# A change to a kernel

A Trainium2 kernel in raw Bass. Each change is traced through the code before it is run; then its result is given, and at the end why.

## The inputs

From the reference program:

~~~python
D_MODEL = 2048
BATCH = 1
SEQ = 256
DEPTH = 1
DEC_BATCH = 8
DEC_SEQ = 4
PAST_LEN = 256
PAGE_SIZE = 128
N_HEADS = 16
N_KV_HEADS = 4
GROUP = N_HEADS // N_KV_HEADS
HEAD_DIM = 64
CMP_STRIDE = 16
CMP_LEN = 2 * CMP_STRIDE
SEL_LEN = 64
N_SEL = 16
WINDOW = 512
Q_BLOCK = 128
FORCE_BONUS = 1e3
N_BUCKETS = 32
MAX_DISTANCE = 128
D_RNN = 1024
N_RNN_BLOCKS = 16
RNN_BLOCK = D_RNN // N_RNN_BLOCKS
CONV_WIDTH = 4
LRU_C = 8.0
D_FF = ((8 * D_MODEL + 3 * 256 - 1) // (3 * 256)) * 256
ALPHA = (2.0 * DEPTH) ** 0.25
BETA = (8.0 * DEPTH) ** -0.25
Q_W = N_HEADS * HEAD_DIM
KV_W = 2 * N_KV_HEADS * HEAD_DIM
IN_SPLITS = (Q_W, KV_W, KV_W, KV_W, 3 * N_HEADS, D_RNN, D_RNN, 2 * D_MODEL)
N_IN = Q_W + 3 * KV_W + 3 * N_HEADS + 2 * D_RNN + 2 * D_MODEL
kernel_name = 'nsa_rglru_hybrid_step'
~~~

The reference program's inputs, by name, type and shape:

~~~text
x_prompt: float32 [1, 256, 2048]
x_sample: float32 [8, 4, 2048]
c_prompt: float32 [1, 2048]
c_sample: float32 [8, 2048]
cache_cmp_kv: float32 [1, 20, 128, 2, 4, 64]
cache_slc_kv: float32 [1, 20, 128, 2, 4, 64]
cache_win_kv: float32 [1, 8, 256, 2, 4, 64]
state_conv: float32 [1, 8, 3, 1024]
state_rnn_h: float32 [1, 8, 1024]
page_table: int32 [8, 2]
rel_bias: float32 [32, 16]
w_ada: float32 [1, 2048, 12288]
b_ada: float32 [1, 12288]
w_in: float32 [1, 2048, 8752]
b_in: float32 [1, 8752]
cmp_pos: float32 [1, 2, 32, 64]
cmp_w1: float32 [1, 2, 32, 64, 64]
cmp_w2: float32 [1, 2, 64, 64]
w_attn_o: float32 [1, 1024, 2048]
conv_w: float32 [1, 4, 1024]
conv_b: float32 [1, 1024]
lru_wa: float32 [1, 16, 64, 64]
lru_ba: float32 [1, 1024]
lru_wi: float32 [1, 16, 64, 64]
lru_bi: float32 [1, 1024]
lru_lambda: float32 [1, 1024]
w_rnn_o: float32 [1, 1024, 2048]
w_out: float32 [1, 2048, 2048]
w_ffn_in: float32 [1, 2048, 11264]
w_ffn_out: float32 [1, 5632, 2048]
ln_g: float32 [1, 2, 2048]
ln_b: float32 [1, 2, 2048]
~~~

## The kernel

This version passes the check below. Parts that the changes do not touch are left out, as marked.

~~~python
from contextlib import ExitStack
import concourse.bass as bass
from concourse import mybir
F32 = mybir.dt.float32
F32R = mybir.dt.float32r
I32 = mybir.dt.int32
ACT = mybir.ActivationFunctionType
ALU = mybir.AluOpType
AX = mybir.AxisListType
P = 128
D = 2048
DC = D // P
TP, DEC_B, DEC_S = 256, 8, 4
TS = DEC_B * DEC_S
T = TP + TS
# ... lines 16 to 18 left out
H, KVH, HD = 16, 4, 64
NP_ = 8
PAST, PAGE = 256, 128
STRIDE, CMP = 16, 32
CHUNKS = PAST // STRIDE
NCMP = CHUNKS - 1
DR = 1024
RC = DR // P
# ... lines 27 to 35 left out
UNIT = DC * P
# ... lines 37 to 41 left out
RV = 512
BZ = 384
NADA = 6 * DC
class Stage:
    def __init__(self, pattern, n, r0, g0, a0=0):
        self.n, self.r0, self.g0, self.a0, self.U = n, r0, g0, a0, len(pattern)
        self.G = [p for p, c in enumerate(pattern) if c == "G"]
        self.A = [p for p, c in enumerate(pattern) if c == "A"]
        assert (n == 1 or self.U % RAW_SLOTS == 0) and len(self.G) % 2 == 0
        self.r_end, self.g_end, self.a_end = r0 + n * self.U, g0 + n * len(self.G), a0 + n * len(self.A)
    def raw(self, i, pos):
        k = i * (self.U // RAW_SLOTS) + (self.r0 + pos) // RAW_SLOTS
        return (self.r0 + pos) % RAW_SLOTS, k
    def rawG(self, i, j):
        n = len(self.G)
# ... lines 57 to 75 stand in the diff
FOUT[0] = Stage("GGGG", 8, FIN[0].r_end, FIN[0].g_end)
FIN[1] = Stage("GGGG", 11, FOUT[0].r_end, FOUT[0].g_end)
FOUT[1] = Stage("GGGG", 8, FIN[1].r_end, FIN[1].g_end)
G1, SH2, SC2, G2 = range(4)
assert NEXT.a_end == NADA
O_FIN = [FIRST.g0, FIN[0].g_end + 16]
O_NEXT, O_REST = NEXT.g0, FIN[0].g0
O_FOUT = [FIN[0].g_end, FIN[0].g_end + 16 + 2 * HALF]
class Chain:
    def __init__(self, eng, sem):
        self.eng, self.sem, self.n, self.i, self.per = eng, sem, 0, None, 0
# ... lines 87 to 91 left out
    def mark(self, ins):
        ins.then_inc(self.sem, 1)
# ... lines 94 to 98 left out
    def wait(self, value):
        self.eng.wait_ge(self.sem, value)
    def __call__(self, ins):
        self.wait(self.mark(ins))
def build(nc, a, out):
    with ExitStack() as ctx:
        def sem(name):
            return ctx.enter_context(nc.semaphore(name))
# ... lines 107 to 110 left out
        relrow = dram("relrow", [H * RV])
# ... lines 112 to 114 left out
        whi = [sbuf(ctx, f"whi{e}", [P, UNIT], F32R) for e in range(2)]
        wlo = [sbuf(ctx, f"wlo{e}", [P, UNIT], F32R) for e in range(2)]
# ... lines 117 to 128 left out
        bank = [ctx.enter_context(nc.psum_tensor(f"bank{b}", [P, 512], F32)) for b in range(8)]
        pz = ExitStack()
        ohr = sbuf(pz, "ohr", [33, 4 + RV])
        rel1 = sbuf(pz, "rel1", [33, H])
        selt = sbuf(pz, "selt", [33, DEC_S, P])
# ... lines 134 to 146 left out
        biasS = sbuf(s1, "biasS", [P, PAST + DEC_S])
        biasCS = sbuf(s1, "biasCS", [P, NCMP])
        late = sbuf(s1, "late", [P, 2 * NCMP + 2 * DC])
        maskC = late[:, 0:2 * NCMP].rearrange("p (q n) -> p q n", q=2)
        btanh = late[:, 2 * NCMP:2 * NCMP + 2 * DC]
# ... lines 152 to 154 left out
        ptab = sbuf(s1, "ptab", [1, 2 * DEC_B], I32)
# ... lines 156 to 158 left out
        xt = sbuf(p0, "xt", [P, DC, T])
        xm = sbuf(p0, "xm", [P, 2, 2, T])
        cond = sbuf(p0, "cond", [P, DC, NSEQ])
        rrow = sbuf(p0, "rrow", [H, RV])
# ... lines 163 to 178 left out
        gb = sbuf(p1, "gb", [6 * NP_, 1])
        wad = sbuf(p1, "wad", [P, 2, RC, HD])
        sp = sbuf(p1, "sp", [P, 6, RC])
        early = sbuf(p1, "early", [P, NP_ + 12 + 10 * RC + 4 * RC * DEC_B])
# ... lines 183 to 211 left out
        ohi = sbuf(p3, "ohi", [P, NP_, T], F32R)
        olo = sbuf(p3, "olo", [P, NP_, T], F32R)
# ... lines 214 to 239 left out
        raw_in = [sem(f"raw_in{s}") for s in range(RAW_SLOTS)]
        raw_used = [sem(f"raw_used{s}") for s in range(RAW_SLOTS)]
        hi_done = sem("hi_done")
        unit_done = sem("unit_done")
        acc_free = [sem("acc_free0"), sem("acc_free1")]
        ada_cp = sem("ada_cp")
# ... lines 246 to 252 stand in the diff
        relrow_out = sem("relrow_out")
        mod_f, mod_hi, mod_lo = sem("mod_f"), sem("mod_hi"), sem("mod_lo")
        gate_t, gt_ok = sem("gate_t"), sem("gt_ok")
        g_out, g_in = sem("g_out"), sem("g_in")
        vt_mm, vt_ok = sem("vt_mm"), sem("vt_ok")
        rows_in, rows_cp, w1_in, cmp_mm, cmp_act = sem("rows_in"), sem("rows_cp"), [sem("w1k_in"), sem("w1v_in")], sem("cmp_mm"), sem("cmp_act")
        tail_cp, cmp_sum = sem("tail_cp"), sem("cmp_sum")
        w2_mm, kc_ok = sem("w2_mm"), sem("kc_ok")
        st_pre, st_conv = sem("st_pre"), sem("st_conv")
        conv_ok, rgate_mm, rg_act, q_ok, sq_ok, y_ok = (sem(n) for n in (
            "conv_ok", "rgate_mm", "rg_act", "q_ok", "sq_ok", "y_ok"))
        gy_ok, wc_ok = sem("gy_ok"), sem("wc_ok")
        bz_in, k_in, v_in, staged, scored, p_set = (sem(n) for n in (
            "bz_in", "k_in", "v_in", "staged", "scored", "p_set"))
        s_read, exped, p_ok, pt_mm, pt_act, pt_dve, pv_mm, o_ok = (sem(n) for n in (
            "s_read", "exped", "p_ok", "pt_mm", "pt_act", "pt_dve", "pv_mm", "o_ok"))
        mg_out, mgl_in = [sem("mg_out0"), sem("mg_out1")], [sem("mgl_in0"), sem("mgl_in1")]
        osp_hi, osp_lo, m_add, m_hi, m_ok = sem("osp_hi"), sem("osp_lo"), sem("m_add"), sem("m_hi"), sem("m_ok")
        z_ok, zs_add, ln_mean, ln_c, ln_sq, ln_var, ln_std, ln_n, ln_out = (sem(n) for n in (
            "z_ok", "zs_add", "ln_mean", "ln_c", "ln_sq", "ln_var", "ln_std", "ln_n", "ln_out"))
        ln_m0, sq_add, ln_d, ln_v, ln_r, ln_db, ln_rb = (sem(n) for n in (
            "ln_m0", "sq_add", "ln_d", "ln_v", "ln_r", "ln_db", "ln_rb"))
        z_pre, z_res, mod_p, ln_set, ln_bs, ln_pc, ln_pn = (sem(n) for n in (
            "z_pre", "z_res", "mod_p", "ln_set", "ln_bs", "ln_pc", "ln_pn"))
        h_hi, h_lo = sem("h_hi"), sem("h_lo")
        ln_last = sem("ln_last")
        stored, y_out = sem("stored"), sem("y_out")
        dve_c, pool_c, act_c = sem("dve_c"), sem("pool_c"), sem("act_c")
        def f32(ap):
            return ap.bitcast(F32)
        def split_hi(act, st_, i, j, size=UNIT):
            s, k = st_.rawG(i, j)
            e = (st_.g0 + j) % 2
            act.wait_ge(raw_in[s], k * 16 + 16)
            after(act, unit_done, st_.g(i, j) - 1)
            nc.scalar.copy(whi[e][:, 0:size], raw[:, s, 0:size]).then_inc(hi_done, 1)
        def split_lo(dve, st_, i, j, size=UNIT):
            s, k = st_.rawG(i, j)
            e = (st_.g0 + j) % 2
            dve.wait_ge(hi_done, st_.g(i, j) + 1)
            nc.vector.tensor_tensor(wlo[e][:, 0:size], raw[:, s, 0:size], f32(whi[e][:, 0:size]),
                                    ALU.subtract).then_inc(raw_used[s], 1)
# ... lines 295 to 298 left out
        def raw_of(n):
            if n < 16:
                return OUT.raw(n // 4, n % 4)
            return FIRST.raw(0, n - 16) if n < 20 else NEXT.raw(0, 0)
        last_user = {17: 12, 18: 13, 19: 14, 20: 15}
        def split_hi_n(act, n):
# ... lines 305 to 307 left out
            act.wait_ge(unit_done, OUT.g0 + user + 1)
# ... lines 309 to 323 left out
        def kv_written(eng):
            read_out(eng, KVS.g0, KVS.n - 1, 4, 3)
# ... lines 326 to 330 left out
        def grp(t, c0, n):
            return t[:, c0:c0 + n, TP:T].rearrange("p c (b s) -> p c b s", s=DEC_S)
        ORDER = (0, 1, 2, 6, 3, 4, 7, 5)
        def over(q):
            return z[:, 2 * q:2 * q + 2, :]
# ... lines 336 to 342 stand in the diff
        def _(sp):
            def load(st_, i, pos, first=False):
                s, k = st_.raw(i, pos)
                if not first:
                    sp.wait_ge(raw_used[s], k)
                if st_ in FOUT:
                    r = i * st_.U + (pos + st_.n * st_.U * FOUT.index(st_))
                    sp.dma_start(raw[:, s, 0:KUNIT], a["w_ffn_out_units"][r]).then_inc(raw_in[s], 16)
                else:
                    r0 = st_.r0 - (FOUT[0].n * FOUT[0].U if st_ is FIN[1] else 0)
                    r = i * st_.U + (r0 + pos)
                    sp.dma_start(raw[:, s], a["w_units"][r]).then_inc(raw_in[s], 16)
            sp.dma_start(cond[:], a["cond"]).then_inc(c_in, 16)
            for pos in range(INIT.U):
                if pos in INIT.A:
                    load(INIT, 0, pos, first=pos < RAW_SLOTS)
                else:
                    q = pos // 5
                    sp.dma_start(xt[:, 2 * q:2 * q + 2, :], a["x"][:, 2 * q:2 * q + 2, :]).then_inc(x_in, 16)
                    s, k = INIT.raw(0, pos)
                    sp.wait_ge(raw_used[s], k)
                    sp.dma_start(raw[:, s, 0:EARLY * 2 * P], a["w_units"][pos][:, 0:EARLY * 2 * P]).then_inc(raw_in[s], 16)
            for st_ in (QS, KVS, RNN, MRG, CMB, OUT, FIRST, NEXT, FIN[0], FOUT[0], FIN[1], FOUT[1]):
                if st_.n == 1:
# ... lines 367 to 369 left out
                with sp.Fori(0, st_.n) as i:
                    for pos in range(st_.U):
                        load(st_, i, pos)
            for n, q in enumerate(ORDER):
                if n < 7:
                    sp.wait_ge(ln_out, 2 * n + 2)
                else:
                    sp.wait_ge(ln_out, 15)
                    sp.wait_ge(ln_last, 1)
                sp.dma_start(out["y"][:, 2 * q:2 * q + 2, :], z[:, 2 * q:2 * q + 2, :]).then_inc(y_out, 16)
            sp.wait_ge(y_out, 16 * 8)
            sp.wait_ge(stored, 16 * 3)
        @block.gpsimd
        def _(pool):
# ... lines 384 to 386 left out
            for n, (dst, v) in enumerate(((condp, 0.0), (selt, 0.0), (rel1[32:33, :], 1.0),
                           (w2b, 0.0), (wcur, 0.0), (ones, 1.0 / D), (epst, EPS), (gs, 0.0))):
                one(pool.memset(dst if isinstance(dst, bass.AP) else dst[:], v), pool_set, n + 1)
            pool.wait_ge(bias_ok, 1)
            pool.dma_start(relrow.rearrange("(h y) -> h y", h=H), rrow[:]).then_inc(relrow_out, 16)
            pool.wait_ge(relrow_out, 16)
            pool.wait_ge(mod_lo, 8)
            for h in range(2):
                half = slice(64 * h, 64 * h + 64)
                pool.dma_start(w2b[half, :, half], a["cmp_w2"].rearrange("k d e -> d k e")).then_inc(w_in_s, 16)
                for w, name in enumerate(("lru_wa", "lru_wi")):
                    pool.dma_start(wad[half, w],
                                   a[name].rearrange("(c a) d e -> a d c e", a=2)[h]).then_inc(w_in_s, 16)
# ... lines 400 to 414 left out
            pool.wait_ge(b_in, SMALL)
            pool.wait_ge(unit_done, QS.g0 + 2)
# ... lines 417 to 420 left out
            pool.tensor_copy(gTs[:].rearrange("c (s b) -> c s b", s=DEC_S),
                             gT[:, TP:T].rearrange("c (b s) -> c s b", s=DEC_S)).then_inc(pool_c, 1)
# ... lines 423 to 454 left out
            pool.wait_ge(w_in_s, 16 * 6)
# ... lines 456 to 470 left out
            def load_keys(t):
# ... lines 472 to 474 left out
                pool.dma_start(ks[:, 1, :, 0:PAST], a["win_k"][t]).then_inc(k_in, 16)
# ... lines 476 to 499 left out
            for n in range(2 * DC):
                read_out(pool, MRG.g0, n // 4, 4, n % 4)
# ... lines 502 to 522 left out
            pool.dma_start(z[:], a["x"]).then_inc(z_in, 16)
# ... lines 524 to 527 left out
            for n, q in enumerate((6, 7)):
# ... lines 529 to 531 left out
                if n == 0:
                    pool.wait_ge(ln_bs, 2)
                pool.wait_ge(ln_pc, n + 1)
# ... lines 535 to 557 stand in the diff
                    pe.wait_ge(raw_in[s], k * 16 + 16)
                    for q in range(4):
                        ins = pe.matmul(bank[6][32 * q:32 * q + 32, :], condp[:, 4 * q + u % 4, :],
                                        raw[:, s, q * 512:(q + 1) * 512], start=u % 4 == 0, stop=u % 4 == 3)
                    ins.then_inc(raw_used[s], 1)
            def a_turn(q):
                pe.wait_ge(ada_cp, q + 1)
                for e in range(4):
                    ins = pe.matmul(bank[6][:, 16 * e:16 * e + NSEQ], adp[:, e, :], selq[:], start=True, stop=True)
                ins.then_inc(ada_t, 1)
            def a_part(st_, i, u):
                s, k = st_.raw(i, st_.A[u])
                n = st_.a0 + i * len(st_.A) + u - INIT.a_end
                group, kc = n // DC, n % DC
                pe.wait_ge(raw_in[s], k * 16 + 16)
                if kc == 0:
                    pe.wait_ge(ada_cp, 8 + group - 1) if group > 1 else pe.wait_ge(ada_out, 8)
                for q in range(4):
# ... lines 576 to 587 stand in the diff
                pe.wait_ge(mod_lo, q + 1)
                s, k = INIT.rawG(0, q)
                pe.wait_ge(raw_used[s], k + 1)
                wt = (whi[q % 2], wlo[q % 2])
                for u in range(EARLY):
                    for c in range(2):
# ... lines 594 to 630 stand in the diff
            ins.then_inc(gate_t, 1)
            kv_written(pe)
            for br in range(2):
# ... lines 634 to 642 left out
            def compress(kv):
                pe.wait_ge(w1_in[kv], 16)
                pe.wait_ge(w_in_s, 16 * 6)
# ... lines 646 to 650 left out
                after(pe, rg_act, (RNN.n - 1) * 2 * kv)
                rows = cmp_rows[:].rearrange("p r (k l n) -> p (r k) l n", k=2, l=STRIDE)
                for l in range(STRIDE):
                    for tap in range(2):
                        for h in range(2):
                            half = slice(64 * h, 64 * h + 64)
                            to = half if tap == 0 else slice(64 - 64 * h, 128 - 64 * h)
# ... lines 658 to 660 left out
            def compress_out(kv):
# ... lines 662 to 664 left out
                else:
                    for g2 in range(2):
                        cols_ = slice(g2 * P, (g2 + 1) * P)
# ... lines 668 to 670 left out
                            ins = pe.matmul(bank[4][64 * h:64 * h + NCMP, cols_], hv[:, g2, DEC_B, :], w2b[:, 1, :],
                                            start=True, stop=True)
                    ins.then_inc(w2_mm, 1)
# ... lines 674 to 680 stand in the diff
                        compress(kv)
                    if kv is not None and j == 1:
                        compress_out(kv)
# ... lines 684 to 693 left out
            for i in range(1, RNN.n - 1):
                recurrent(i)
            recurrent(RNN.n - 1, 1)
            pe.wait_ge(kc_ok, 3)
            def score(t):
                g2 = t // 4
                halves = [(h, slice(64 * h, 64 * h + 64)) for h in range(2)]
                for h, half in halves:
                    pe.matmul(bank[4 + h][:, 0:TP], qT[half, t, 0:P], kvT[half, 1:3, g2, 0:P], start=True, stop=True)
                for qt in range(2):
                    c0 = TP + NCMP * qt
                    for h, half in halves:
                        ins = pe.matmul(bank[4 + h][:, c0:c0 + NCMP], qT[half, t, qt * P:(qt + 1) * P], kcT[half, g2, DEC_B, :],
# ... lines 707 to 714 left out
                for br in range(2):
                    for g in range(KVH):
# ... lines 717 to 740 left out
            def weigh(t):
# ... lines 742 to 759 left out
                for g_ in range(2):
                    pair = [(g, bank[7][64 * (g % 2):64 * (g % 2) + 64, g_ * 16:g_ * 16 + 16], slice(64 * g, 64 * g + 64))
# ... lines 762 to 771 left out
            for n in range(2 * DC):
                b = (MRG.g0 + n) % 2
                pe.wait_ge(acc_free[b], (MRG.g0 + n) // 2)
                g_unit(MRG, n // 4, n % 4, DC, [(b, 0, *X, 0, True, True)])
                if n == 0:
                    group_turn(SH2)
                if n == 1:
                    pe.wait_ge(ada_out, 8 + SH2 + 1)
# ... lines 780 to 785 left out
            def merge(i):
                for j in range(4):
                    b = (CMB.g0 + j) % 2
                    pe.wait_ge(acc_free[b], i * 2 + (CMB.g0 + j) // 2)
                    ready = None
                    if i == 0 and j == 0:
                        def ready(kk):
# ... lines 793 to 799 stand in the diff
                pe.wait_ge(zs_add, 14 * n + 8)
                pe.matmul(bank[2][:, 0:T], ones[:], zsum[:], start=True, stop=True).then_inc(ln_mean, 1)
            def out_unit(n, ready=None):
# ... lines 803 to 806 left out
                three(w_of(n), DC, [(b, 0, *X, 0, True, True)], ready).then_inc(unit_done, 1)
            for n in range(16):
                out_unit(n, (lambda kk: pe.wait_ge(m_ok, kk + 1)) if n == 0 else None)
# ... lines 810 to 840 left out
            norm(0, lambda m: [a_part(FIRST, 0, u) for u in ((0,) if m == 0 else (1, 2, 3))])
            last = (FIRST.g0 + 3) % 2
# ... lines 843 to 846 left out
            pe.wait_ge(acc_free[last], (FIRST.g0 + 1 - last) // 2)
            for kk in range(DC):
                if kk % 2 == 0:
                    pe.wait_ge(mod_lo, 8 + kk // 2 + 1)
                for u in range(4):
                    ins = step(bank[first_bank[u]][:, 0:T], w_of(16 + u), slice(kk * P, (kk + 1) * P), X, kk,
                               kk == 0, kk == DC - 1)
                    if kk == DC - 1:
                        ins.then_inc(unit_done, 1)
            for i in range(NEXT.n):
                for j in range(4):
# ... lines 858 to 860 left out
                    if i == 0 and j == 0:
                        s, k = raw_of(20)
                        pe.wait_ge(raw_used[s], k + 1)
# ... lines 864 to 870 stand in the diff
                    for j in range(4):
                        b = (o0 + j) % 2
                        pe.wait_ge(acc_free[b], i * 2 + (o0 + j) // 2)
                        g_unit(FIN[half], i, j, DC, [(b, 0, *X, 0, True, True)])
# ... lines 875 to 877 left out
                def fout(i):
                    for j in range(4):
# ... lines 880 to 884 left out
                        g_unit(FOUT[half], i, j, KS, [(b, 0, hhi, hlo, KS * (j % 2), j % 2 == 0, j % 2 == 1)])
# ... lines 886 to 894 left out
                    with pe.Fori(5, FOUT[1].n) as i:
                        fout(i)
# ... lines 897 to 908 stand in the diff
                after(act, ada_t, i * (len(st_.A) // 4) + (st_.a0 // 4 + m))
                act.wait_ge(raw_used[s], k + 1)
# ... lines 911 to 915 left out
                nc.scalar.copy(adp[:].rearrange("p e n -> p (e n)"), bank[6 + group % 2][:]).then_inc(ada_cp, 1)
            def mod_high(n, tm, q, slot):
# ... lines 918 to 925 stand in the diff
                    nc.scalar.activation(sp[:, 1, :], sp[:, 0, :], ACT.Exp, scale=-1.0).then_inc(act_set, 1)
            split_hi(act, QS, 0, 0)
            for j in range(2):
                split_hi(act, QS, 0, j + 1)
                if j == 0:
                    act.wait_ge(unit_done, QS.g0 + 1)
                    nc.scalar.activation(gT[:], bank[0][0:48, 0:T], ACT.Sigmoid, bias=gb[:]).then_inc(acc_free[0], 1)
            with act.Fori(0, KVS.n) as i:
                for j in range(4):
                    split_hi(act, KVS, i, j + 1)
            group_copy(KVS, G1)
            def compress_act(kv):
# ... lines 938 to 943 left out
                dst = hk[:] if kv == 0 else hv[:].rearrange("p g s n -> p (g s n)")
                nc.scalar.activation(dst, hsum[:, 0:n], ACT.Silu, bias=hsum[:, n:n + 1]).then_inc(cmp_act, 1)
            def compress_copy(kv):
# ... lines 947 to 950 left out
                else:
                    nc.scalar.copy(vcs[:], bank[5][0:DEC_B * NCMP, 0:256])
                    for h in range(2):
                        rows = slice(64 * h, 64 * h + NCMP)
                        ins = nc.scalar.copy(vcp[rows, :], bank[4][rows, 0:256])
                    ins.then_inc(kc_ok, 1)
            act.wait_ge(dve_set, 3)
            def recurrent(i, kv=None):
                for j in range(4):
# ... lines 960 to 970 left out
                    if j % 2:
                        act.wait_ge(unit_done, RNN.g(i, j) + 1)
# ... lines 973 to 986 left out
                        nc.scalar.activation(av[:, 0:L], rg[:, 0:L], ACT.Exp, scale=sp[:, 5, bass.ds(c, 1)],
                                             bias=sp[:, 5, bass.ds(c, 1)]).then_inc(gy_ok, 1)
# ... lines 989 to 995 left out
            def merge_gate(n):
                b = (MRG.g0 + n) % 2
                act.wait_ge(unit_done, MRG.g0 + n + 1)
                after(act, mg_out[n % 2], 16 * (n // 2))
                nc.scalar.activation(mg[:, n % 2], bank[b][:, 0:T], ACT.Tanh, scale=0.5,
                                     bias=btanh[:, n:n + 1]).then_inc(acc_free[b], 1)
# ... lines 1002 to 1024 left out
            for n in range(2 * DC):
# ... lines 1026 to 1032 left out
                if n == 2 * DC - 1:
                    act.wait_ge(o_ok, 16)
                    for dst, src in ((ohi, qT), (yhi, yv)):
                        for q in range(4):
                            nc.scalar.copy(dst[:, 2 * q:2 * q + 2, :], src[:, 2 * q:2 * q + 2, :]).then_inc(osp_hi, 1)
            merge_gate(2 * DC - 1)
            with act.Fori(0, CMB.n) as i:
# ... lines 1040 to 1044 left out
                act.wait_ge(z_in, 16)
# ... lines 1046 to 1048 left out
            def squares(n, c):
                z0, c0, a0 = 32 * n, 8 * n, 7 * n
                def square(dst, c, size=2):
                    return nc.scalar.activation(dst, z[:, c:c + size, :], ACT.Square).then_inc(ln_sq, 1)
# ... lines 1053 to 1055 left out
                elif c == 10:
                    act.wait_ge(ln_c, c0 + 2)
                    square(sqsum[:], 0)
                    act.wait_ge(ln_c, c0 + 3)
                    square(sq[:, 0], 2)
                elif c == 11:
                    act.wait_ge(z_ok, z0 + 10)
                    square(sq[:, 1], 8)
                    act.wait_ge(ln_c, c0 + 5)
                    act.wait_ge(sq_add, a0 + 1)
                    square(sq[:, 0], 4)
                elif c == 12:
                    act.wait_ge(ln_c, c0 + 6)
# ... lines 1069 to 1106 left out
            for j in range(4):
                act.wait_ge(unit_done, FIRST.g0 + 4)
# ... lines 1109 to 1114 left out
            def fin_act(st_, o0, c0, i, last):
                for j in range(4):
# ... lines 1117 to 1119 left out
                    act.wait_ge(unit_done, st_.g(i, j) + 1)
# ... lines 1121 to 1130 left out
            for half in range(2):
                def fin(i, last):
                    fin_act(FIN[half], (O_REST, O_FIN[1])[half], (8, HALF)[half], i, last)
                def fout(i, last):
                    for j in range(4):
                        if last and j == 3:
                            if half == 0:
                                split_hi(act, FOUT[half], i, j + 1, UNIT)
                        else:
                            split_hi(act, FOUT[half], i, j + 1, KUNIT)
# ... lines 1141 to 1166 left out
                    nc.scalar.activation(z[:, c, :], z[:, c, :], ACT.Identity, scale=lnp[:, 1, 0, c:c + 1],
                                         bias=lnp[:, 1, 1, c:c + 1]).then_inc(ln_out, 1)
        @block.vector
# ... lines 1170 to 1175 stand in the diff
            gate1 = bada[:, 2 * DC:3 * DC]
            v.tensor_scalar(gate1, gate1, 1.0, None, ALU.add)
            rest = bada[:, 4 * DC:6 * DC]
            ch(v.tensor_scalar(rest, rest, 1.0, None, ALU.add))
            def a_out(q):
                dve.wait_ge(ada_t, q + 1)
                v.tensor_tensor(ada[:, bass.ds(q * 4, 4), :], bank[6][:, 0:64].rearrange("p (e s) -> p e s", e=4)[:, :, 0:NSEQ],
                                bc(bada[:, bass.ds(q * 4, 4)], NSEQ), ALU.add).then_inc(ada_out, 1)
            def group_out(group):
                dve.wait_ge(ada_t, 8 + group + 1)
                first = (2 + group) * DC
                v.tensor_tensor(ada[:, first:first + DC, :].rearrange("p (q e) s -> p e q s", e=4),
                                bank[4][:].rearrange("p (e q s) -> p e q s", e=4, q=4)[:, :, :, 0:NSEQ],
                                bc(bada[:, first:first + DC].rearrange("p (q e) -> p e q", e=4), NSEQ),
                                ALU.add).then_inc(ada_out, 1)
            def mod_full(n, src, tm, q, slot):
# ... lines 1192 to 1198 left out
                cols_ = src[:, bass.ds(q * 2, 2), TP:T].rearrange("p c (b s) -> p c b s", s=DEC_S)
                ch(v.tensor_tensor(new, cols_, bc(ada[:, bass.ds(scale, 2), 1:NSEQ], DEC_S), ALU.mult))
                v.tensor_tensor(new, new, bc(ada[:, bass.ds(shift, 2), 1:NSEQ], DEC_S), ALU.add).then_inc(mod_f, 1)
# ... lines 1202 to 1206 left out
            def softplus():
                lam = lrup[:, 3, :]
                ch(v.tensor_scalar(sp[:, 1, :], lam, -1.0, None, ALU.mult))
                v.tensor_tensor(sp[:, 0, :], lam, sp[:, 1, :], ALU.max).then_inc(dve_set, 1)
                dve.wait_ge(act_set, 1)
                e_, z_, z2, s_ = sp[:, 1, :], sp[:, 2, :], sp[:, 3, :], sp[:, 4, :]
# ... lines 1213 to 1219 left out
                ch(v.scalar_tensor_tensor(s_, s_, 1.0, z_, ALU.add, ALU.mult))
                ch(v.tensor_scalar(e_, lam, -1.0, 0.0, ALU.mult, ALU.max))
                ch(v.scalar_tensor_tensor(s_, s_, 2.0, e_, ALU.mult, ALU.add))
# ... lines 1223 to 1249 stand in the diff
            for u in range(EARLY):
                ins = v.tensor_scalar(qT[:, u, :], bank[EARLY_BANK[u]][:, 0:T], qb[:, u:u + 1], SCALE, ALU.add, ALU.mult)
                if u < 2:
                    ins.then_inc(acc_free[u], INIT.g_end // 2)
            for j in range(2):
                split_lo(dve, QS, 0, j + 1)
            dve.wait_ge(unit_done, QS.g0 + 2)
            v.tensor_scalar(qT[:, EARLY, :], bank[1][:, 0:T], qb[:, EARLY:EARLY + 1], SCALE, ALU.add, ALU.mult).then_inc(acc_free[1], 1)
            with dve.Fori(0, KVS.n) as i:
                for j in range(4):
                    b = (KVS.g0 + j) % 2
                    split_lo(dve, KVS, i, j + 1)
                    dve.wait_ge(unit_done, KVS.g(i, j) + 1)
# ... lines 1263 to 1270 left out
            def chain_rnn(c):
# ... lines 1272 to 1284 left out
                v.tensor_tensor(yv[:, bass.ds(c, 1), TP:T].squeeze(1).rearrange("p (b s) -> p b s", s=DEC_S), starts(th, 4),
                                gy[:, TP:T].rearrange("p (b s) -> p b s", s=DEC_S), ALU.mult).then_inc(y_ok, 1)
            def compress_sum(kv):
# ... lines 1288 to 1290 left out
                late = tail[:].rearrange("p (r n) -> p r n", n=CHUNKS)
                v.tensor_tensor(hsum[:].rearrange("p (r n) -> p r n", n=NCMP), lead[:, :, 0:NCMP], late[:, :, 1:CHUNKS],
                                ALU.add).then_inc(cmp_sum, 1)
            def recurrent(i, before=True, kv=None):
                for j in range(4):
# ... lines 1296 to 1303 left out
                    if j % 2 == 0:
                        b = (RNN.g0 + j) % 2
                        dve.wait_ge(unit_done, RNN.g(i, j) + 1)
# ... lines 1307 to 1334 left out
            def weighed(t):
# ... lines 1336 to 1338 left out
                v.tensor_copy(qT[:, :, t * DEC_S + TP:(t + 1) * DEC_S + TP],
                              bank[7][:, 0:32].rearrange("p (c s) -> p c s", s=DEC_S)).then_inc(o_ok, 2)
            pc4 = pcs[:, :, 0:NCMP].rearrange("p (q h) n -> p q h n", q=2)
            def scored_first(t):
# ... lines 1343 to 1346 left out
                for h in range(2):
                    for q in range(2):
                        x0 = CMP - 1 + P * (1 - q)
                        c0 = TP + NCMP * q
# ... lines 1351 to 1424 left out
            with dve.Fori(0, CMB.n) as i:
                for j in range(4):
# ... lines 1427 to 1429 left out
                    dve.wait_ge(unit_done, CMB.g(i, j) + 1)
# ... lines 1431 to 1440 left out
            def gated(o0, i, per, j, g, z0):
# ... lines 1442 to 1445 left out
                v.tensor_tensor(zt[:].rearrange("p (b s) -> p b s", s=DEC_S),
                                bank[b][:, TP:T].rearrange("p (b s) -> p b s", s=DEC_S),
                                bc(ada[:, bass.ds(n + g, 1), 1:NSEQ].squeeze(1), DEC_S), ALU.mult).then_inc(acc_free[b], 1)
# ... lines 1449 to 1454 left out
            def shifted(n, c):
                c0, a0, s0 = 8 * n, 7 * n, 9 * n
# ... lines 1457 to 1462 left out
                if c == 9:
# ... lines 1464 to 1466 left out
                    dve.wait_ge(ln_c, c0 + 3)
                elif c == 10:
                    for q in (5, 2, 3):
                        center(q)
                    dve.wait_ge(ln_c, c0 + 6)
                elif c == 11:
# ... lines 1473 to 1475 left out
                    dve.wait_ge(ln_c, c0 + 8)
# ... lines 1477 to 1497 left out
            for c in range(16):
# ... lines 1499 to 1502 left out
                if c == 2:
                    dve.wait_ge(ada_out, 8 + SC2 + 1)
# ... lines 1505 to 1510 left out
                dve.wait_ge(unit_done, OUT.g0 + c + 1)
# ... lines 1512 to 1532 left out
            def mod_sample(q):
# ... lines 1534 to 1539 left out
                v.tensor_tensor(new, new, bc(ada[:, 3 * DC + 2 * q:3 * DC + 2 * q + 2, 1:NSEQ], DEC_S), ALU.add).then_inc(mod_f, 1)
# ... lines 1541 to 1560 left out
            dve.wait_ge(unit_done, FIRST.g0 + 4)
            for j in (1, 3):
                fin_dve(bank[3 if j == 1 else (FIRST.g0 + 3) % 2], FIRST.g0, 0, 0, j)
            with dve.Fori(0, NEXT.n) as i:
                for j in range(4):
                    split_lo(dve, NEXT, i, j + 1)
                    if j % 2:
                        dve.wait_ge(unit_done, NEXT.g(i, j) + 1)
                        fin_dve(bank[(O_NEXT + j) % 2], O_NEXT, 2, i, j)
            ch(v.memset(zsum[:], 0.0))
            for half in range(2):
                def fin(i, last):
                    o0 = (O_REST, O_FIN[1])[half]
                    for j in range(4):
                        split_lo(dve, FIN[half], i, j + 1, KUNIT if last and j == 3 else UNIT)
                        if j % 2:
                            dve.wait_ge(unit_done, FIN[half].g(i, j) + 1)
                            fin_dve(bank[(o0 + j) % 2], o0, (8, HALF)[half], i, j)
                def fout(i, last):
                    for j in range(4):
# ... lines 1581 to 1585 left out
                        if j % 2:
                            late = half == 1 and isinstance(i, int)
                            if late:
                                shifted(1, 2 * i + j // 2)
                            dve.wait_ge(unit_done, FOUT[half].g(i, j) + 1)
# ... lines 1591 to 1598 left out
                if half == 0:
                    group_out(G2)
                    dve.wait_ge(ada_out, 8 + G2 + 1)
# ... lines 1602 to 1700 left out
    ins = {
        "w_units": units, "w_ffn_out_units": fo, "x": feat(x), "cond": feat(c),
        "keep": flat(cols(b_ada[0])[:, ada_order], selq,
                     np.stack([np.stack([cols(ln_g[0][n]), cols(ln_b[0][n])], 1) for n in range(2)], 1),
                     np.eye(P, dtype=np.float32)),
        "ohr": one_hot(259 - np.arange(4 + RV)), "rel": rel_bias[:, heads.reshape(-1)],
# ... lines 1707 to 1724 left out
    ins, n_phys = lay_out(**{k: np.asarray(v) for k, v in inputs.items()})
# ... lines 1726 to 1742 left out
~~~

## The check

Each version is built for the chip and then run in the instruction-level simulator with its race detector on. The run must end, and the outputs must be finite and agree with the reference within bounds. A version can fail by a data race, a semaphore race, a deadlock, NaN or inf, wrong values, a read of memory that it has not written, or a refusal by the build. The simulator fills memory that was never written with NaN and refuses most reads of bytes that still belong to an earlier tile.

## Change 1, to the kernel above

~~~diff
--- before.py
+++ after.py
@@ -57,19 +57,19 @@
         return self.raw(i, self.U * (j // n) + self.G[j % n])
     def g(self, i, j):
         return i * len(self.G) + (self.g0 + j)
-INIT = Stage("AAAAG" * 8, 1, 0, 0, 0)
+INIT = Stage("AAAAG" * 7 + "GAAAA", 1, 0, 0, 0)
 EARLY = 7
 QS = Stage("GAAGAA", 1, INIT.r_end, INIT.g_end, INIT.a_end)
-KVS = Stage("GAGAGAGA", 3, QS.r_end, QS.g_end, QS.a_end)
-RNN = Stage("GAGAGAGA", 4, KVS.r_end, KVS.g_end, KVS.a_end)
+KVS = Stage("GGAAGGAA", 3, QS.r_end, QS.g_end, QS.a_end)
+RNN = Stage("GGAAGGAA", 4, KVS.r_end, KVS.g_end, KVS.a_end)
 MRG = Stage("GGGG", 8, RNN.r_end, RNN.g_end)
 SCORE = (2, 5, 9, 12, 16, 19, 23, 26)
 TURN = tuple(n + 2 for n in SCORE)
 WEIGH = tuple(n + 3 for n in SCORE)
-CMB = Stage("GAGAGAGA", 4, MRG.r_end, MRG.g_end, RNN.a_end)
+CMB = Stage("GGAAGGAA", 4, MRG.r_end, MRG.g_end, RNN.a_end)
 OUT = Stage("GGGG", 4, CMB.r_end, CMB.g_end)
 FIRST = Stage("GGGGAAAA", 1, OUT.r_end, OUT.g_end, CMB.a_end)
-NEXT = Stage("GAGAGAGA", 3, FIRST.r_end, FIRST.g_end, FIRST.a_end)
+NEXT = Stage("GGAAGGAA", 3, FIRST.r_end, FIRST.g_end, FIRST.a_end)
 FIN = [None, None]
 FOUT = [None, None]
 FIN[0] = Stage("GGGG", 7, NEXT.r_end, NEXT.g_end)
@@ -246,7 +246,7 @@
         ada_t = sem("ada_t")
         ada_out = sem("ada_out")
         c_in, x_in, w_in_s, z_in = sem("c_in"), sem("x_in"), sem("w_in_s"), sem("z_in")
-        a_in, b_in = sem("a_in"), sem("b_in")
+        a_in, b_in, t_in = sem("a_in"), sem("b_in"), sem("t_in")
         pool_set, dve_set, act_set = sem("pool_set"), sem("dve_set"), sem("act_set")
         early_ok = sem("early_ok")
         cond_ok, bias_mm, bias_ok = sem("cond_ok"), sem("bias_mm"), sem("bias_ok")
@@ -336,7 +336,7 @@
         def both(t):
             return t.unsqueeze(1).broadcast_to([P, 2, T])
         block = ctx.enter_context(nc.Block())
-        SMALL = 16 * 6
+        SMALL = 16 * 4
         N_POOL = 8
         EARLY_BANK = (0, 1, 2, 3, 4, 5, 7)
         @block.sync
@@ -535,23 +535,23 @@
                 pool.tensor_tensor(over(q), over(q), both(rstd[:]), ALU.mult).then_inc(ln_pn, 1)
         @block.tensor
         def _(pe):
-            def g_unit(st_, i, j, kin, parts, ready=None):
+            def g_unit(st_, i, j, kin, parts, ready=None, m=P):
                 s, k = st_.rawG(i, j)
                 e = (st_.g0 + j) % 2
                 pe.wait_ge(raw_used[s], k + 1)
-                three((whi[e], wlo[e]), kin, parts, ready).then_inc(unit_done, 1)
+                three((whi[e], wlo[e]), kin, parts, ready, m).then_inc(unit_done, 1)
             def step(acc, wt, w, x, c, start, stop):
                 pe.matmul(acc, wt[1][:, w], x[0][:, c, :], start=start, stop=False)
                 pe.matmul(acc, wt[0][:, w], x[1][:, c, :], start=False, stop=False)
                 return pe.matmul(acc, wt[0][:, w], x[0][:, c, :], start=False, stop=stop)
-            def three(wt, kin, parts, ready=None):
+            def three(wt, kin, parts, ready=None, m=P):
                 for b, k0, mh, ml, c0, start, stop in parts:
                     for kk in range(kin):
                         if ready:
                             ready(k0 + kk)
-                        w = slice((k0 + kk) * P, (k0 + kk + 1) * P)
-                        m = step(bank[b][:, 0:T], wt, w, (mh, ml), c0 + kk, start and kk == 0, stop and kk == kin - 1)
-                return m
+                        w = slice((k0 + kk) * P, (k0 + kk) * P + m)
+                        ins = step(bank[b][0:m, 0:T], wt, w, (mh, ml), c0 + kk, start and kk == 0, stop and kk == kin - 1)
+                return ins
             def a_units(st_, i, us):
                 for u in us:
                     s, k = st_.raw(i, st_.A[u])
@@ -576,12 +576,19 @@
                     ins = pe.matmul(bank[6 + group % 2][32 * q:32 * q + 32, :], condp[:, kc, :],
                                     raw[:, s, q * 512:(q + 1) * 512], start=kc == 0, stop=kc == DC - 1)
                 ins.then_inc(raw_used[s], 1)
+            def a_parts(st_, i, u):
+                if u % 2:
+                    a_part(st_, i, u - 1)
+                    a_part(st_, i, u)
             def group_turn(group):
                 pe.wait_ge(ada_cp, 8 + group + 1)
                 pe.wait_ge(ada_out, 8 + group)
                 for e in range(4):
                     ins = pe.transpose(bank[4][:, e * P:(e + 1) * P], adp[:, e, :], ident[:])
                 ins.then_inc(ada_t, 1)
+            pe.wait_ge(t_in, 32)
+            pe.wait_ge(pool_set, 3)
+            pe.matmul(bank[5][0:H, 0:RV], rel1[:], ohr[:, 4:4 + RV], start=True, stop=True)
             pe.wait_ge(cond_ok, 1)
             X = (xhi, xlo)
             def early_unit(q):
@@ -594,37 +601,46 @@
                         n = (c * EARLY + u) * P
                         ins = step(bank[EARLY_BANK[u]][:, 0:T], wt, slice(n, n + P), X, 2 * q + c, q + c == 0, q + c == 8)
                 ins.then_inc(unit_done, 1)
-            for q in range(8):
-                pe.wait_ge(ada_out, q) if q else pe.wait_ge(a_in, 16)
-                a_units(INIT, 0, range(4 * q, 4 * q + 4))
-                a_turn(q)
-                if q == 0:
-                    pe.wait_ge(pool_set, N_POOL)
-                    pe.wait_ge(dve_set, 1)
-                    pe.matmul(bank[5][0:H, 0:RV], rel1[:], ohr[:, 4:4 + RV], start=True, stop=True)
-                    for s in range(DEC_S):
-                        pe.matmul(bank[2][:, 0:PAST + DEC_S], selt[:, s, :], ohr[:, 3 - s:3 - s + PAST + DEC_S],
-                                  start=s == 0, stop=s == 3)
+            def table(u):
+                if u == 2:
                     for s in range(DEC_S):
                         ins = pe.matmul(bank[3][:, 0:NCMP], selt[:, s, :],
                                         ohr[:, 34 - s:34 - s + STRIDE * NCMP:STRIDE], start=s == 0, stop=s == 3)
                     ins.then_inc(bias_mm, 1)
+                    return
+                for s in (2 * u, 2 * u + 1):
+                    pe.matmul(bank[2][:, 0:PAST + DEC_S], selt[:, s, :], ohr[:, 3 - s:3 - s + PAST + DEC_S],
+                              start=s == 0, stop=s == 3)
+            for q in range(8):
+                if q:
+                    pe.wait_ge(ada_out, q)
+                    a_units(INIT, 0, range(4 * q, 4 * q + 4))
+                else:
+                    for u in range(4):
+                        a_units(INIT, 0, (u,))
+                        if u == 0:
+                            pe.wait_ge(dve_set, 1)
+                        if u < 3:
+                            table(u)
+                    pe.wait_ge(a_in, 16)
+                a_turn(q)
+                if q == 1:
                     pe.wait_ge(bias_ok, 1)
-                else:
+                if q:
                     early_unit(q - 1)
             early_unit(7)
-            def plain(st_, i, j, ready=None):
+            def plain(st_, i, j, ready=None, m=P):
                 b = (st_.g0 + j) % 2
                 after(pe, acc_free[b], i * (len(st_.G) // 2) + (st_.g0 + j) // 2)
-                g_unit(st_, i, j, DC, [(b, 0, *X, 0, True, True)], ready)
+                g_unit(st_, i, j, DC, [(b, 0, *X, 0, True, True)], ready, m)
             for j in range(2):
-                plain(QS, 0, j)
+                plain(QS, 0, j, m=6 * NP_ if j == 0 else P)
                 for u in (2 * j, 2 * j + 1):
                     a_part(QS, 0, u)
             for i in range(KVS.n):
                 for j in range(4):
                     plain(KVS, i, j)
-                    a_part(KVS, i, j)
+                    a_parts(KVS, i, j)
             read_out(pe, QS.g0, 0, 2, 0)
             for tt in range(2):
                 ins = pe.transpose(bank[5][:, tt * 48:tt * 48 + 48], gT[:, tt * P:(tt + 1) * P], ident[0:48, 0:48])
@@ -674,7 +690,7 @@
             def recurrent(i, kv=None):
                 for j in range(4):
                     plain(RNN, i, j)
-                    a_part(RNN, i, j)
+                    a_parts(RNN, i, j)
                     if i == 0 and j == 1:
                         group_turn(G1)
                     if kv is not None and j == 0:
@@ -793,7 +809,7 @@
                             if kk % 2 == 0:
                                 pe.wait_ge(osp_lo, kk // 2 + 1)
                     g_unit(CMB, i, j, RC, [(b, 0, ohi, olo, 0, True, True), (2 + b, RC, yhi, ylo, 0, True, True)], ready)
-                    a_part(CMB, i, j)
+                    a_parts(CMB, i, j)
             for i in range(CMB.n):
                 merge(i)
             def shift_mean(n):
@@ -864,7 +880,7 @@
                         three(w_of(20), DC, [(b, 0, *X, 0, True, True)]).then_inc(unit_done, 1)
                     else:
                         g_unit(NEXT, i, j, DC, [(b, 0, *X, 0, True, True)])
-                    a_part(NEXT, i, j)
+                    a_parts(NEXT, i, j)
             for half in range(2):
                 st_, o0 = FIN[half], (O_REST, O_FIN[1])[half]
                 def fin(i):
@@ -897,12 +913,13 @@
             norm(1, lambda m: None)
         @block.scalar
         def _(act):
+            act.dma_start(rel1[0:32, :], a["rel"]).then_inc(t_in, 16)
+            act.dma_start(ohr[:], a["ohr"]).then_inc(t_in, 16)
             act.dma_start(keep[:], a["keep"]).then_inc(a_in, 16)
             act.wait_ge(c_in, 16)
             act.wait_ge(pool_set, 1)
             nc.scalar.activation(condp[:, :, 0:NSEQ], cond[:], ACT.Silu).then_inc(cond_ok, 1)
-            for dst, name in ((ohr[:], "ohr"), (rel1[0:32, :], "rel"), (early[:], "early"), (late[:], "late"), (gb[:], "b_gate"),
-                              (ptab[:], "page_table")):
+            for dst, name in ((early[:], "early"), (late[:], "late"), (gb[:], "b_gate"), (ptab[:], "page_table")):
                 act.dma_start(dst, a[name]).then_inc(b_in, 16)
             def a_copy(st_, i, m):
                 s, k = st_.raw(i, st_.A[4 * m + 3])
@@ -918,8 +935,11 @@
                 act.wait_ge(mod_f, q + (8 * n + 1))
                 nc.scalar.copy(xhi[:, bass.ds(q * 2, 2), :], tm[:, slot]).then_inc(mod_hi, 1)
             for q in range(8):
+                if q == 7:
+                    split_hi(act, INIT, 0, q, EARLY * 2 * P)
                 a_copy(INIT, 0, q)
-                split_hi(act, INIT, 0, q, EARLY * 2 * P)
+                if q < 7:
+                    split_hi(act, INIT, 0, q, EARLY * 2 * P)
                 mod_high(0, xm, q, q % 2)
                 if q == 1:
                     act.wait_ge(dve_set, 2)
@@ -1170,6 +1190,13 @@
         def _(dve):
             ch = Chain(dve, dve_c)
             v = nc.vector
+            dve.wait_ge(t_in, 32)
+            dve.wait_ge(pool_set, 3)
+            for s in range(DEC_S):
+                for h in range(2):
+                    ins = v.tensor_copy(selt[:, s, :].rearrange("k (g m) -> k g m", m=32)[:, h:KVH:2, s:16:DEC_S],
+                                        rel1[:].rearrange("k (g r h) -> k g r h", g=2, h=2)[:, :, :, h])
+            ins.then_inc(dve_set, 1)
             dve.wait_ge(a_in, 16)
             scales = bada[:, 0:2 * DC].rearrange("p (m k) -> p m k", k=4)[:, :, 2:4]
             v.tensor_scalar(scales, scales, 1.0, None, ALU.add)
@@ -1223,27 +1250,23 @@
                 ch(v.tensor_scalar(sp[:, 5, :], s_, -0.5 * LRU_C, None, ALU.mult))
                 ch(v.tensor_scalar(lrup[:, 1:3, :], lrup[:, 1:3, :], 0.5, None, ALU.mult))
                 v.tensor_scalar(s_, s_, 0.5 * LRU_C, None, ALU.mult).then_inc(dve_set, 1)
-            dve.wait_ge(b_in, SMALL)
-            dve.wait_ge(pool_set, N_POOL)
-            for s in range(DEC_S):
-                for h in range(2):
-                    ins = v.tensor_copy(selt[:, s, :].rearrange("k (g m) -> k g m", m=32)[:, h:KVH:2, s:16:DEC_S],
-                                        rel1[:].rearrange("k (g r h) -> k g r h", g=2, h=2)[:, :, :, h])
-            ins.then_inc(dve_set, 1)
-            v.tensor_scalar(btanh[:], btanh[:], 0.5, None, ALU.mult)
+            dve.wait_ge(bias_mm, 1)
+            v.tensor_copy(rrow[:], bank[5][0:H, 0:RV][:, ::-1])
+            v.tensor_copy(biasS[:], bank[2][:, 0:PAST + DEC_S])
+            v.tensor_copy(biasCS[:], bank[3][:, 0:NCMP]).then_inc(bias_ok, 1)
             for q in range(8):
+                if q == 7:
+                    split_lo(dve, INIT, 0, q, EARLY * 2 * P)
                 a_out(q)
                 dve.wait_ge(x_in, 16 * (q + 1))
                 dve.wait_ge(ada_out, q + 1)
                 mod_full(0, xt, xm, q, q % 2)
-                if q == 0:
-                    dve.wait_ge(bias_mm, 1)
-                    v.tensor_copy(rrow[:], bank[5][0:H, 0:RV][:, ::-1])
-                    v.tensor_copy(biasS[:], bank[2][:, 0:PAST + DEC_S])
-                    v.tensor_copy(biasCS[:], bank[3][:, 0:NCMP]).then_inc(bias_ok, 1)
-                split_lo(dve, INIT, 0, q, EARLY * 2 * P)
+                if q < 7:
+                    split_lo(dve, INIT, 0, q, EARLY * 2 * P)
                 mod_low(0, xm, q, q % 2)
                 if q == 1:
+                    dve.wait_ge(b_in, SMALL)
+                    v.tensor_scalar(btanh[:], btanh[:], 0.5, None, ALU.mult)
                     softplus()
             split_lo(dve, QS, 0, 0)
             dve.wait_ge(unit_done, INIT.g_end)
~~~

### Trace

1. Hunks in order.
- Stage patterns: INIT becomes `"AAAAG" * 7 + "GAAAA"`; KVS, RNN, CMB and NEXT become `"GGAAGGAA"`. This touches raw slots, `raw_in` and `raw_used`.
- Semaphores: `t_in` is added; `SMALL` goes from 96 to 64.
- PE `g_unit`, `three`, `plain`: a width `m`. QS unit 0 uses `m=48` in bank 0.
- PE: `a_parts` pairs the A units; the `rel1` matmul into bank 5 moves to the start; `table` spreads banks 2 and 3 over q=0. The `pool_set, N_POOL` wait goes, `a_in` moves, and `bias_ok` moves to q=1.
- RNN, CMB, NEXT: `a_part` becomes `a_parts`.
- ACT: `rel` and `ohr` DMAs come first, on `t_in`; `split_hi` precedes `a_copy` at q=7.
- DVE: the `selt` copies come first; bank 5, 2 and 3 evacuation precedes the q loop; `split_lo` is first at q=7; the `b_in` wait and `btanh` move to q=1; the `N_POOL` wait goes.

2. INIT slots. Its length stays 40. `RAW_SLOTS` is in a left-out line; the assert makes it divide MRG's 4, so 4 is taken. G positions are 4, 9, ..., 34, 35; the last A's are 36..39. On SP, `q = pos // 5` gives 34→6 and 35→7, so each x slice is still loaded once. Position 35 is slot 3, k=8; it waits `raw_used[3]` ≥ 8, met by the eight uses 3, 7, ..., 31. Position 39 waits ≥ 9, so it now needs `split_lo` of unit 7.

3. Does that close a cycle at q=7? PE trip 7 needs position 39, hence DVE's `split_lo(7)`, which waits `hi_done` ≥ 8, hence ACT's `split_hi(7)`. That waits for position 35 and, through `after(act, unit_done, 6)`, for early unit 5. PE runs `early_unit(5)` in trip 6, needing `mod_lo` ≥ 6 from DVE trip 5. Position 35 needs position 31, an A of PE trip 6. ACT issues `split_hi(7)` before `a_copy(7)`, and DVE issues `split_lo(7)` before `a_out(7)`, which waits for `ada_t` 8. Everything needed lies in trip 6 or earlier. Had the old order stayed, `a_copy(7)` would have waited for position 39 ahead of the split it depends on; the `if q == 7` lines prevent that.

4. Counts at q=7. `a_copy` takes `A[31]` = 39: slot 3, k=9, wait ≥ 10, the PE increment after 36..39. `early_unit(7)` takes slot 3, k=8, wait ≥ 9, met by `split_lo(7)`. Could position 39's increment stand in for it? No: load 39 itself waits for 9. `early_unit(6)`: slot 2, k=8, value 9 from position 34; position 38 loads only after that. QS position 0 is slot 0, k=10, needing position 36. Consistent.

5. Steady stages. KVS starts at raw 46: positions 0..7 fall on slots 2,3,0,1,2,3,0,1. G0 G1 A0 A1 match PE's order: `plain` 0, `plain` 1, then `a_parts` with u=1 runs 0 and 1. Trip 0: load 4 needs G0 split, load 5 needs G1 split, load 6 needs A0 on PE after G1. `split_hi` of G2 waits unit G0. All dependencies point backward; the middle trip repeats this. On the last trip `split_hi(KVS, i, 4)` gives position 8, RNN's position 0, a G. RNN and CMB hand on likewise; NEXT's position 0 stays G, so `raw_of(20)` holds.

6. RNN with `compress` at j=0: A0 is now consumed after `compress`. Could a load be held meanwhile? Loads 4 and 5 precede load 6 and need only G splits; G1's split no longer queues behind A0. `group_turn(G1)` still follows A0 and A1. Group boundaries: 4+12, 16, 16, 4+12 units, so `kc == 0` falls on the same stages, only later on PE, which cannot advance a bank reuse. CMB and NEXT pair the same way. `group_copy`'s wait is left out; its last A is position 7 in both patterns.

7. `m=48`. Weight columns `kk*P` to `kk*P+48` feed `bank[0][0:48, 0:T]`. The only printed reader of that unit is `gT` from `bank[0][0:48, 0:T]`. Output starts at partition 0, one bank, 288 columns. `start=True` on the first matmul clears quadrants 0 and 1, and later groups in bank 0 start afresh. The rename of the loop's `m` to `ins` is complete: `return ins`. Legal and covered.

8. Front tables. Two DMAs of 16 on `t_in`, so 32 means both landed, as the Trainium skill's DMA page requires of a full count. `pool_set` ≥ 3 covers `condp`, `selt` and `rel1[32:33]`, first three in the memset list (`one`'s body is left out). DVE then writes `selt` and raises `dve_set` to 1; PE waits for it before `table(0)`. `table(0)` does s=0,1, `table(1)` s=2,3 into bank 2, `table(2)` all four into bank 3, then `bias_mm`. The interleaved A units accumulate in bank 6, so no zero region is shared, by the PSUM page's bank rule. Bank 5's matmul is earlier on PE, and the TensorE page states matmuls complete in program order.

9. DVE now blocks on `bias_mm` before `a_out(0)`. PE reaches it after three A units, needing only `t_in` 32, `pool_set` 3, `cond_ok`, raw loads and `dve_set` 1, already raised. ACT's `a_copy(0)` needs DVE only through `dve_set` 1, already raised. PE then waits `a_in` before `a_turn(0)`, its first read of `selq`. No cycle. Early unit 0 overwrites banks 2, 3 and 5 first at q=1, behind `bias_ok` ≥ 1.

10. `b_in`: four DMAs (`early`, `late`, `gb`, `ptab`) make 64, matching SMALL for pool and DVE. First DVE readers are `btanh` and `softplus` at q=1, behind the wait. ACT's `gb` read comes after its `dve_set` ≥ 2 wait, which DVE raises after `b_in`. `dve_set` still runs 1, 2, 3.

11. Removed `N_POOL` waits. These ordered `w2b`, `wcur`, `ones`, `epst` and `gs` memsets against PE and DVE. For `w2b` and `ones`, PE's `pe.wait_ge(w_in_s, 16 * 6)` in `compress` rests on DMAs pool issues after those memsets, provided `one` waits for each. `epst` and `gs` have no printed access besides the memset. `wcur`'s writer and its waits are left out; an early DVE or ACT write there, around the `vt_mm` copies, is the open question.

12. Host layout of `w_units` must follow the new patterns; its code is left out, and the printed lines decide nothing. The SP indices run by raw position for every stage whose pattern changed.

13. Weighing: the slot counts, trip 7, the tables and the narrow matmul all close. The riskiest new access is the raw slot 3 pair at positions 35 and 39, closed by `split_lo(dve, INIT, 0, q, EARLY * 2 * P)` ahead of `a_out(q)`. What remains is the weakened pool ordering on `wcur`, a possible data race on unseen lines. The forecast is a pass.

Verdict before the run: it passes the check (chance of passing: 77 in 100).

### Result

The version failed with a semaphore race.

~~~text
SemaphoreRace: DVE (I-12804) waits for semaphore $116 x_in >= 112, which can be met by SP (I-123) (incremented it to 112) and also by SP (I-126) (incremented it to 128): on hardware the wait may pass after either.
~~~

## Trying a fix

DVE's wait `x_in >= 112` belongs to trip 6 and counts the seven slices of positions 4 to 34. SP's increment to 128 comes from slice 7. The pattern `"AAAAG" * 7 + "GAAAA"` moved its DMA from position 39 to 35. In the old place, load 38 came first: it waits `raw_used[2] >= 9`, raised by `split_lo(6)`, which follows that DVE wait. Now only load 34 precedes it, waiting `raw_used[2] >= 8` from PE's use of position 30. Neither the DVE wait nor slice 6's completion precedes slice 7. A repair that keeps slice 7 on `x_in` and leaves that wait as it is can supply one of those orders. Issuing slice 7 at position 39, after load 38, restores the first without a new wait and keeps the last G at 35. Slices 0 to 6 keep their places.

~~~diff
--- before.py
+++ after.py
@@ -355,9 +355,10 @@
             sp.dma_start(cond[:], a["cond"]).then_inc(c_in, 16)
             for pos in range(INIT.U):
+                if pos % 5 == 4:
+                    q = pos // 5
+                    sp.dma_start(xt[:, 2 * q:2 * q + 2, :], a["x"][:, 2 * q:2 * q + 2, :]).then_inc(x_in, 16)
                 if pos in INIT.A:
                     load(INIT, 0, pos, first=pos < RAW_SLOTS)
                 else:
-                    q = pos // 5
-                    sp.dma_start(xt[:, 2 * q:2 * q + 2, :], a["x"][:, 2 * q:2 * q + 2, :]).then_inc(x_in, 16)
                     s, k = INIT.raw(0, pos)
                     sp.wait_ge(raw_used[s], k)
~~~

The condition `pos % 5 == 4` selects 4 to 34 and 39, so eight slices still bring `x_in` to 128. Slice 7 now follows `split_lo(6)` through load 38. No cycle appears: load 38 needs no slice 7, and `split_lo(7)`, which load 39 awaits, comes before DVE's wait for 128. The remaining risks are a hidden fault in the host layout or in the weakened pool ordering of `wcur`, both on left-out lines. Chance of passing: 82 in 100.

The patched version passed the check.

The run confirms that `pos % 5 == 4` removes the reported race and that no other fault showed; the patched version was not run on a chip. It cures the fault and adds only the order the kernel had before, giving up the earlier issue of slice 7. "only load 34 precedes it" is too narrow: load 33 does too, but waits only for `split_lo(5)`. The slot numbers rest on four slots, inferred from a left-out line.

## Why change 1 failed

The deciding rule: an increment that a wait does not count is safe if it is ordered after the wait or after the increments counted; the new pattern left slice 7 with neither. The Trainium skill's DMA page gives the harm: two DMAs in flight on one semaphore can fill a count before the first has landed, so on a chip DVE could read `xt[:, 12:14, :]` stale. That was not run.

The trace in hindsight. Step 2 came closest: "34→6 and 35→7, so each x slice is still loaded once." It counted the transfers and closed there; no step visited `x_in`, and step 1 did not list it among the semaphores touched. It was taken unchecked that the x loads stay spaced as before. The SP branch shows the x DMA ahead of `sp.wait_ge(raw_used[s], k)`, and the new tail leaves no A load between the last two G positions.

Steps 3 and 4, which carry the order of the raw slots at q=7, hold on the assumption of four slots. Step 13's "What remains is the weakened pool ordering on `wcur`" is false: trip 6's `x_in` wait was open, and that, not the raw slot 3 pair, was the risky access.

Step 11's suspicion about `wcur` is no reported fault. The patched version drops the same `N_POOL` waits and passed the simulator; the chip is not settled by that.

To carry over. When a change moves DMAs that share one cumulative semaphore, or alters the waits between them, check for each wait that every increment it does not count is ordered after the wait, or after the increments it counts. Waits on other semaphores between the two issues may have been the only thing giving that order.
